# PEER down-projection of the second token tile: half of the output columns moved from TensorE/PSUM to a running sum on VectorE in SBUF

A Trainium2 kernel in raw Bass, reviewed for correctness before it was run.

## The reference

~~~python
import math
import jax, jax.numpy as jnp
from jax import lax
import numpy as np
D_MODEL = 2048
BATCH = 1
SEQ = 256
DEPTH = 1
N_META = 16
RWKV_HEAD = 64
RWKV_HEADS = D_MODEL // RWKV_HEAD
RWKV_DIM = RWKV_HEADS * RWKV_HEAD
DECAY_LORA = 96
ICL_LORA = 96
GATE_LORA = 256
DECAY_SCALE = math.exp(-0.5)
GN_EPS = 64e-5
POOL_WINDOWS = (2, 4, 8, 16)
POOL_GROUPS = len(POOL_WINDOWS)
POOL_DIM = D_MODEL // 2
POOL_GROUP_DIM = POOL_DIM // POOL_GROUPS
N_BRANCHES = 2
RWKV_SPLITS = (RWKV_DIM, RWKV_DIM, RWKV_DIM, DECAY_LORA, ICL_LORA, GATE_LORA)
RWKV_COLS = sum(RWKV_SPLITS)
IN_COLS = RWKV_COLS + POOL_DIM + N_BRANCHES * D_MODEL
PEER_HEADS = 8
PEER_TOPK = 16
N_KEYS = 128
N_EXPERTS = N_KEYS * N_KEYS
PEER_KEY_DIM = 256
PEER_HALF = PEER_KEY_DIM // 2
PEER_BLOCK = 128
DN_ALPHA = (2.0 * DEPTH) ** 0.25
DN_BETA = (8.0 * DEPTH) ** -0.25
LN_EPS = 1e-5
kernel_name = 'hybrid_rwkv7_pool_peer_deepnorm'
def layer_norm(x, g, b):
    xf = x.astype(jnp.float32)
    mu = jnp.mean(xf, axis=-1, keepdims=True)
    var = jnp.mean(jnp.square(xf - mu), axis=-1, keepdims=True)
    return ((xf - mu) * lax.rsqrt(var + LN_EPS) * g + b).astype(x.dtype)
def token_shift(u):
    return jnp.pad(u[:, :-1], ((0, 0), (1, 0), (0, 0)))
def rwkv7_scan(r, w, k, v, kk, a):
    def step(S, inp):
        r_t, w_t, k_t, v_t, kk_t, a_t = inp
        sa = jnp.einsum('bhij,bhj->bhi', S, -kk_t)
        S = (S * w_t[:, :, None, :]
             + sa[..., None] * (kk_t * a_t)[:, :, None, :]
             + v_t[..., None] * k_t[:, :, None, :])
        y_t = jnp.einsum('bhij,bhj->bhi', S, r_t)
        return S, y_t
    B, T, H, N = r.shape
    xs = tuple(jnp.moveaxis(z, 1, 0) for z in (r, w, k, v, kk, a))
    S0 = jnp.zeros((B, H, N, N), jnp.float32)
    _, y = lax.scan(step, S0, xs)
    return jnp.moveaxis(y, 0, 1)
def rwkv7_branch(p, mu_shift, w0, w_w2, a0, w_a2, w_g2, k_k, k_a, r_k, gn_g, gn_b):
    B, T, _ = p.shape
    pf = p.astype(jnp.float32)
    pf = pf + (token_shift(pf) - pf) * mu_shift
    cuts = np.cumsum(RWKV_SPLITS)[:-1].tolist()
    r, k, v, wl, al, gl = jnp.split(pf, cuts, axis=-1)
    decay = jnp.exp(-DECAY_SCALE * jax.nn.sigmoid(w0 + jnp.tanh(wl) @ w_w2))
    a = jax.nn.sigmoid(a0 + al @ w_a2)
    g = jax.nn.sigmoid(gl) @ w_g2
    heads = lambda z: z.reshape(B, T, RWKV_HEADS, RWKV_HEAD)
    kk = heads(k * k_k)
    kk = kk / jnp.maximum(jnp.linalg.norm(kk, axis=-1, keepdims=True), 1e-12)
    k = k * (1.0 + (a - 1.0) * k_a)
    r_h, k_h, v_h, a_h, w_h = heads(r), heads(k), heads(v), heads(a), heads(decay)
    y = rwkv7_scan(r_h, w_h, k_h, v_h, kk, a_h)
    ym = jnp.mean(y, axis=-1, keepdims=True)
    yv = jnp.mean(jnp.square(y - ym), axis=-1, keepdims=True)
    y = ((y - ym) * lax.rsqrt(yv + GN_EPS)).reshape(B, T, RWKV_DIM) * gn_g + gn_b
    bonus = jnp.sum(r_h * k_h * r_k, axis=-1, keepdims=True) * v_h
    y = (y + bonus.reshape(B, T, RWKV_DIM)) * g
    return y.astype(p.dtype)
def causal_pool_minus_identity(u, window):
    T = u.shape[1]
    c = jnp.pad(jnp.cumsum(u, axis=1), ((0, 0), (1, 0), (0, 0)))
    t = jnp.arange(T)
    lo = jnp.maximum(t + 1 - window, 0)
    cnt = jnp.minimum(t + 1, window).astype(jnp.float32)
    return (c[:, 1:] - c[:, lo]) / cnt[None, :, None] - u
def pool_branch(u, w_pool, pool_scale):
    B, T, _ = u.shape
    ug = u.astype(jnp.float32).reshape(B, T, POOL_GROUPS, POOL_GROUP_DIM)
    pooled = jnp.stack([causal_pool_minus_identity(ug[:, :, gi], win)
                        for gi, win in enumerate(POOL_WINDOWS)], axis=2)
    mixed = jnp.einsum('btgc,gcd->btgd', pooled, w_pool).reshape(B, T, POOL_DIM)
    return (mixed * pool_scale).astype(u.dtype)
def peer_ffn(h, w_q, sub_keys, u_table, v_table):
    B, T, D = h.shape
    xt = h.reshape(B * T, D)
    n = xt.shape[0]
    q = (xt @ w_q).reshape(n, PEER_HEADS, 2, PEER_HALF)
    s = jnp.einsum('nhpc,pkc->nhpk', q, sub_keys).astype(jnp.float32)
    sv, si = lax.top_k(s, PEER_TOPK)
    cand = (sv[:, :, 0, :, None] + sv[:, :, 1, None, :]).reshape(n, PEER_HEADS, PEER_TOPK * PEER_TOPK)
    cand_idx = (si[:, :, 0, :, None] * N_KEYS + si[:, :, 1, None, :]).reshape(n, PEER_HEADS, PEER_TOPK * PEER_TOPK)
    top_s, pos = lax.top_k(cand, PEER_TOPK)
    experts = jnp.take_along_axis(cand_idx, pos, axis=-1)
    gates = jax.nn.softmax(top_s, axis=-1)
    n_pad = (-n) % PEER_BLOCK
    xb = jnp.pad(xt, ((0, n_pad), (0, 0))).reshape(-1, PEER_BLOCK, D)
    eb = jnp.pad(experts, ((0, n_pad), (0, 0), (0, 0))).reshape(-1, PEER_BLOCK, PEER_HEADS, PEER_TOPK)
    gb = jnp.pad(gates, ((0, n_pad), (0, 0), (0, 0))).reshape(-1, PEER_BLOCK, PEER_HEADS, PEER_TOPK)
    def block(args):
        xblk, eblk, gblk = args
        u = u_table[eblk]
        act = jax.nn.gelu(jnp.einsum('nd,nhkd->nhk', xblk, u).astype(jnp.float32), approximate=False) * gblk
        v = v_table[eblk]
        return jnp.einsum('nhk,nhkd->nd', act.astype(v.dtype), v)
    out = lax.map(block, (xb, eb, gb)).reshape(-1, D)[:n]
    return out.reshape(B, T, D).astype(h.dtype)
def setup_inputs(seed: int = 0) -> dict:
    key = jax.random.key(seed)
    ks = iter(jax.random.split(key, 40))
    nrm = lambda shape, scale: jax.random.normal(next(ks), shape, jnp.float32) * scale
    uni = lambda shape, lo, hi: jax.random.uniform(next(ks), shape, jnp.float32, lo, hi)
    L, D = DEPTH, D_MODEL
    return {
        'x': nrm((BATCH, SEQ, D), 1.0),
        'meta_tokens': nrm((N_META, D), 1.0),
        'ln_in_g': 1.0 + nrm((D,), 0.05),
        'ln_in_b': nrm((D,), 0.05),
        'w_in': nrm((L, D, IN_COLS), D ** -0.5),
        'mu_shift': uni((L, RWKV_COLS), 0.0, 1.0),
        'w0': uni((L, RWKV_DIM), -4.0, 2.0),
        'w_w2': nrm((L, DECAY_LORA, RWKV_DIM), DECAY_LORA ** -0.5),
        'a0': nrm((L, RWKV_DIM), 0.5),
        'w_a2': nrm((L, ICL_LORA, RWKV_DIM), ICL_LORA ** -0.5),
        'w_g2': nrm((L, GATE_LORA, RWKV_DIM), GATE_LORA ** -0.5),
        'k_k': 0.85 + nrm((L, RWKV_DIM), 0.05),
        'k_a': 1.0 + nrm((L, RWKV_DIM), 0.05),
        'r_k': nrm((L, RWKV_HEADS, RWKV_HEAD), 0.1),
        'gn_g': 1.0 + nrm((L, RWKV_DIM), 0.05),
        'gn_b': nrm((L, RWKV_DIM), 0.05),
        'w_pool': nrm((L, POOL_GROUPS, POOL_GROUP_DIM, POOL_GROUP_DIM), POOL_GROUP_DIM ** -0.5),
        'pool_scale': 1.0 + nrm((L, POOL_DIM), 0.1),
        'b_gate': nrm((L, N_BRANCHES, D), 0.1),
        'w_branch_a': nrm((L, RWKV_DIM, D), RWKV_DIM ** -0.5),
        'w_branch_b': nrm((L, POOL_DIM, D), POOL_DIM ** -0.5),
        'w_out': nrm((L, D, D), DN_BETA * D ** -0.5),
        'ln1_g': 1.0 + nrm((L, D), 0.05),
        'ln1_b': nrm((L, D), 0.05),
        'w_q_peer': nrm((L, D, PEER_HEADS * PEER_KEY_DIM), D ** -0.5),
        'sub_keys': nrm((L, 2, N_KEYS, PEER_HALF), PEER_HALF ** -0.5),
        'u_table': nrm((L, N_EXPERTS, D), D ** -0.5),
        'v_table': nrm((L, N_EXPERTS, D), DN_BETA),
        'ln2_g': 1.0 + nrm((L, D), 0.05),
        'ln2_b': nrm((L, D), 0.05),
    }
def reference(x, meta_tokens, ln_in_g, ln_in_b, w_in, mu_shift, w0, w_w2, a0, w_a2, w_g2,
              k_k, k_a, r_k, gn_g, gn_b, w_pool, pool_scale, b_gate, w_branch_a, w_branch_b,
              w_out, ln1_g, ln1_b, w_q_peer, sub_keys, u_table, v_table, ln2_g, ln2_b):
    B = x.shape[0]
    meta = jnp.broadcast_to(meta_tokens[None].astype(x.dtype), (B, N_META, D_MODEL))
    h = layer_norm(jnp.concatenate([meta, x], axis=1), ln_in_g, ln_in_b)
    T = h.shape[1]
    for l in range(DEPTH):
        p = h @ w_in[l]
        p_rwkv = p[..., :RWKV_COLS]
        p_pool = p[..., RWKV_COLS:RWKV_COLS + POOL_DIM]
        p_gate = p[..., RWKV_COLS + POOL_DIM:].reshape(B, T, N_BRANCHES, D_MODEL)
        ya = rwkv7_branch(p_rwkv, mu_shift[l], w0[l], w_w2[l], a0[l], w_a2[l], w_g2[l],
                          k_k[l], k_a[l], r_k[l], gn_g[l], gn_b[l])
        yb = pool_branch(p_pool, w_pool[l], pool_scale[l])
        gate = jax.nn.sigmoid(p_gate + b_gate[l])
        merged = gate[:, :, 0] * (ya @ w_branch_a[l]) + gate[:, :, 1] * (yb @ w_branch_b[l])
        h = layer_norm(DN_ALPHA * h + merged @ w_out[l], ln1_g[l], ln1_b[l])
        h = layer_norm(DN_ALPHA * h + peer_ffn(h, w_q_peer[l], sub_keys[l], u_table[l], v_table[l]),
                       ln2_g[l], ln2_b[l])
    return h[:, N_META:]
_drawn_inputs = setup_inputs
def setup_inputs(seed=0):
    import zlib
    import numpy as np
    out = dict(_drawn_inputs(seed))
    spreads = {}
    factors = {}
    for name, (base, spread) in spreads.items():
        noise = np.random.default_rng([zlib.crc32(name.encode()), seed]).standard_normal(out[name].shape)
        drawn = base * np.exp(spread * noise) if base else spread * noise
        out[name] = __import__('jax').numpy.asarray(drawn.astype(out[name].dtype))
    for name, factor in factors.items():
        out[name] = (out[name] * factor).astype(out[name].dtype)
    return out
~~~

## The kernel before

This version passed the check below.

Parts that the change does not touch are left out, as marked.

~~~python
import concourse.bass as bass
from concourse import mybir
from contextlib import ExitStack
import numpy as np
F32 = mybir.dt.float32
I32 = mybir.dt.int32
U32 = mybir.dt.uint32
F32R = mybir.dt.float32r
ALU = mybir.AluOpType
ACT = mybir.ActivationFunctionType
AX = mybir.AxisListType
P = 128
D = 2048
KT = D // P
META = 16
SEQ = 256
T = META + SEQ
TT = SEQ // P
HEAD = 64
PAIRS = D // P
CH = 64
NCH = 5
TP = NCH * CH
PAD = TP - T
DECAY_LORA = ICL_LORA = 96
GATE_LORA = 256
DECAY = float(np.exp(-0.5))
GN_EPS = 64e-5
LN_EPS = 1e-5
LORA0 = 3 * D
POOL0 = LORA0 + DECAY_LORA + ICL_LORA + GATE_LORA
POOL_DIM = D // 2
POOL_WINDOWS = (2, 4, 8, 16)
GATE0 = POOL0 + POOL_DIM
HEADS = 8
TOPK = 16
N_KEYS = 128
ALPHA = 2.0 ** 0.25
LEVELS = 6
C_ID, C_IOTA, NKEPT = 0, 128, 144
C_ONES, C_SCAN, C_SU, C_IU, C_M1, C_IST, C_LEV = 0, 128, 448, 512, 576, 640, 704
C_CEN = C_LEV + 64 * LEVELS
C_BLK = C_CEN + 64
NCONST = C_BLK + 2
HALF = CH // 2
ROW_ALIGN = 512
# ... lines 47 to 70 left out
NRAW, NVEC = 12, 19
class Core:
    def __init__(self, nc, ctx):
        self.nc, self.ctx, self.sems = nc, ctx, []
    def sem(self, name, kept=False):
        s = self.nc.alloc_semaphore(name)
# ... lines 77 to 82 left out
    def sb(self, name, shape, dt=F32, ctx=None, side="left", align=32):
        return (ctx or self.ctx).enter_context(self.nc.sbuf_tensor(name, shape, dt, side=side, align_bytes=align))
    def ps(self, name, shape, ctx):
        return ctx.enter_context(self.nc.psum_tensor(name, shape, F32))
    def open_weights(self, w, ctx):
# ... lines 88 to 91 left out
        W, A, B = (x.rearrange("(k p) c -> p k c", p=P) for x in (w["w_in"][0], w["w_branch_a"][0], w["w_branch_b"][0]))
# ... lines 93 to 149 left out
def front_stage(k, w):
    nc = k.nc
    with ExitStack() as ctx:
# ... lines 153 to 173 left out
        PIECES = ((0, 0), (0, 1), (1, 0), (1, 1), (0, 2), (1, 2), (0, 3), (1, 3))
        QK, HK = KT // 4, KT // 2
        block = ctx.enter_context(nc.Block())
        @block.sync
        def _(sp):
# ... lines 179 to 186 left out
            for n, (dst, g) in enumerate(((gam, "ln_in_g"), (bet, "ln_in_b"))):
                sp.wait_ge(s_hT, 2 + PIECES.index((n, 3)))
                sp.dma_start(dst, row_broadcast(w[g])).then_inc(s_wide, 16)
            for g in range(3, 6):
                k.load_half(sp, g)
            sp.wait_ge(s_const, 16)
        @block.gpsimd
        def _(pool):
            mu = w["mu_shift"][0, 0:3 * D].rearrange("(r c) -> r c", c=P)
            nc.gpsimd.memset(raw[:], 0.0).then_inc(s_zero, 1)
            nc.gpsimd.memset(k.mu_lora[:], 0.0).then_inc(s_zero, 1)
            pool.wait_ge(s_zero, 2)
            rows = [mu] + [w[n][0].rearrange("(r c) -> r c", c=P) for n in ("w0", "a0", "k_k", "k_a")]
            rows += [w["r_k"][0].rearrange("(r two) c -> r (two c)", two=2)]
# ... lines 201 to 203 left out
            for r in rows:
                done = 0
                while done < r.shape[0]:
                    n = min(r.shape[0] - done, P - at % P)
                    pool.dma_start(raw[at % P:at % P + n, at // P, :], r[done:done + n, :]).then_inc(s_raw, 16)
                    done, at = done + n, at + n
            for i, (c0, n) in enumerate(k.lora_tiles):
                pool.dma_start(k.mu_lora[0:n, i:i + 1], w["mu_shift"][0, c0:c0 + n].rearrange("(n a) -> n a", a=1)).then_inc(s_raw, 16)
        n_dma = 10 + len(k.lora_tiles)
        @block.tensor
        def _(pe):
# ... lines 215 to 243 left out
            def quarter_ready(g):
                pe.wait_ge(s_hT, 1 + TT * (g + 1))
                pe.wait_ge(s_wsplit, g + 1)
            for g in range(2):
# ... lines 248 to 268 left out
        def _(act):
# ... lines 270 to 286 left out
            for n, (t, q) in enumerate(PIECES):
# ... lines 288 to 292 left out
                for j in range(4):
                    kt = 4 * q + j
                    ins = nc.scalar.activation(turned[t][:, kt, :], tp[(n + 1) % 3][:, j * P:(j + 1) * P], ACT.Identity,
                                               scale=gb[:, kt:kt + 1], bias=gb[:, KT + kt:KT + kt + 1])
                ins.then_inc(s_ev, 1)
            round_lora(3)
            for g in range(3):
# ... lines 300 to 319 left out
        def _(dve):
# ... lines 321 to 331 left out
            def centre(i):
                x, n = tiles[i]
                dve.wait_ge(s_rstd, i + 1)
                v.tensor_scalar(x, x, mv[0:n, i, 0:1], rs[0:n, i, 1:2], ALU.subtract, ALU.mult).then_inc(s_h, 1)
            def rounded(n):
                t, q = PIECES[n]
# ... lines 338 to 394 left out
            def residual(g, op, t):
                v.tensor_tensor(k.h[:, t, :], k.h[:, t, :], g, op)
            dve.wait_ge(s_wide, 32)
            dve.wait_ge(s_turn, 1 + 4 * TT)
            residual(gam, ALU.mult, 0)
            mix(0)
# ... lines 401 to 407 left out
ORDER = (
# ... lines 409 to 420 left out
STAGE = {"ahead": -1, "sp": 0, "cv": 0, "f": 0, "e": 0, "kn": 1, "lw": 1, "la": 1, "lg": 1, "ex": 1, "nm": 1, "nr": 1, "bo": 1, "ab": 1,
         "gr": 2, "rb": 2, "lo": 2, "Z": 2, "T": 2, "yf": 2, "t": 2,
         "r": 3, "u": 3, "s": 3, "yc": 3, "gv": 3, "ge": 3, "gy": 3}
WINDOWS_AT = ((1, 0), (1, 2))
GATES = 4
STREAM = ("ahead", "sp", "f", "e")
def rwkv_stage(k, w):
    nc = k.nc
    with ExitStack() as ctx:
# ... lines 430 to 432 left out
        HK = KT // 2
# ... lines 434 to 500 left out
        @block.gpsimd
        def _(pool):
            for t in (*r, *kx, *v, sg, am):
                nc.gpsimd.memset(t[:, 0:PAD], 0.0).then_inc(q["zero"], 1)
# ... lines 505 to 716 left out
        def _(dve):
# ... lines 718 to 825 left out
            def s_(c, p, par):
                if c < NCH - 1:
# ... lines 828 to 832 left out
                    else:
                        ins = n.tensor_scalar(new, s_ps, end, None, ALU.mult)
                    ins.then_inc(q["S"], 1)
                    d()
                    if p == PAIRS - 1 and c in (2, 3):
# ... lines 838 to 862 left out
            window(7)
def norm_variance(nc, stats, mv, rs):
    nc.vector.drain()
    nc.vector.bn_aggr(mv, stats)
# ... lines 867 to 870 left out
def norm_refine(nc, rs):
# ... lines 872 to 877 left out
    nc.vector.drain()
def norm_centre(nc, out, x, mv, gamma):
    return nc.vector.scalar_tensor_tensor(out=out, in0=x, scalar=mv[:, 0:1], in1=gamma, op0=ALU.subtract, op1=ALU.mult)
def norm_scale(nc, x, rs, beta):
    return nc.vector.scalar_tensor_tensor(out=x, in0=x, scalar=rs[:, 2:3], in1=beta, op0=ALU.mult, op1=ALU.add)
def quarter(c):
    return slice(c * 512, (c + 1) * 512)
def row_broadcast(v):
    return v.rearrange("(a d) -> a d", a=1).to_broadcast((P, D))
def merge_stage(k, w):
    nc = k.nc
    groups = len(POOL_WINDOWS)
    with ExitStack() as ctx:
        HK = KT // 2
        parts = [(n, h) for n, kts in enumerate((KT, KT, KT, KT // 2)) for h in range(kts // HK)]
        PARTS = len(parts)
# ... lines 894 to 915 left out
        def _(pe):
            def tile(m, n, xs, between=None):
                hs = [j for j, (o, _) in enumerate(parts) if o == n]
                for j in hs:
# ... lines 920 to 949 left out
        def _(act):
            for m in range(KT):
                for j, (n, h) in enumerate(parts):
# ... lines 953 to 958 left out
                    if n < 2 and h == 1:
                        wait(act, s_done, m - 1)
                        act.wait_ge(k.s_used, g + 1)
                        nc.scalar.activation(gt[m % 2][:, n, :], ps[m % 2][n][:, 0:SEQ], ACT.Sigmoid,
                                             bias=k.vec[:, V_BG0 + n, m:m + 1]).then_inc(s_gate, 1)
                    if m == 0 and j == 3:
                        for y in range(2 * groups):
                            act.wait_ge(s_mix, y // 2 * 2 + 2)
# ... lines 967 to 971 left out
        def _(dve):
# ... lines 973 to 976 left out
            for m in range(KT):
                for j, (n, h) in enumerate(parts):
                    g = first + m * PARTS + j
                    if first + GATES + 1 <= g + 3 < last:
                        k.rest_half(dve, g + 3)
                    if j == 0 and m:
                        keep(m - 1)
                    if m == 0 and j == 3:
                        for y in range(2 * groups):
                            dve.wait_ge(s_yb_high, y // 2 * 2 + 2)
                            v.scalar_tensor_tensor(out=k.ybT[:, y, :].bitcast(F32R), in0=mixed(y), scalar=k.pool_scale[:, y:y + 1],
                                                   in1=k.ybT_high[:, y, :], op0=ALU.mult, op1=ALU.subtract).then_inc(s_yb, 1)
                    if n == 2 and h == 1:
                        dve.wait_ge(s_gate, 2 * m + 2)
                        dve.wait_ge(k.s_used, g + 1)
# ... lines 992 to 998 left out
def residual(k, x, ps):
    return k.nc.vector.scalar_tensor_tensor(out=x, in0=x, scalar=ALPHA, in1=ps, op0=ALU.mult, op1=ALU.add)
def exps(k, act, h, t):
    act.wait_ge(k.s_shift, 2 * h + t + 1)
# ... lines 1003 to 1017 left out
def route(k, dve, h, t):
# ... lines 1019 to 1026 left out
    best16(v, lambda _: tv[:], lambda _: ti[:], lambda _: cand[:].rearrange("p a b -> p (a b)"), lambda _: k.cand2[:], range(1))
    v.tensor_scalar(pij[:, 0], ti[:], 4, None, ALU.logical_shift_right)
    v.tensor_scalar(pij[:, 1], ti[:], 15, None, ALU.bitwise_and)
    v.tensor_tensor(k.gates[:, t, h, :], tv[:], tv[:, 0:1].to_broadcast((P, TOPK)), ALU.subtract).then_inc(k.s_shift, 1)
    d()
# ... lines 1032 to 1044 left out
def out_stage(k, w):
    nc = k.nc
    NB, QK = D // 512, KT // 4
    QUARTERS = 4 * NB
    with ExitStack() as ctx:
# ... lines 1050 to 1063 left out
        GB = slice(P, P + 2)
        W = w["w_out"][0].rearrange("(k p) c -> p k c", p=P)
# ... lines 1066 to 1068 left out
        def _(sp):
            for g in range(2, QUARTERS):
                n, q4 = divmod(g, 4)
                wait(sp, s_split, g - 1)
                sp.dma_start(raw[g % 2][:], W[:, q4 * QK:(q4 + 1) * QK, quarter(n)]).then_inc(s_w[g % 2], 16)
                if g == 3:
                    sp.dma_start(k.keys[:], w["sub_keys"][0].rearrange("s k c -> k s c")).then_inc(s_key_in, 16)
# ... lines 1076 to 1079 left out
                if g in (7, 8):
                    dst, src = ((k.gam, "ln1_g"), (k.bet, "ln1_b"))[g - 7]
                    sp.dma_start(dst[:], row_broadcast(w[src][0])).then_inc(k.s_gb, 16)
                if g in (11, 13):
# ... lines 1084 to 1088 left out
        def _(pe):
# ... lines 1090 to 1097 left out
            def turn(c):
                pe.wait_ge(s_ev, TT * c + 1)
                if c == 1:
                    pe.wait_ge(s_key, 2)
# ... lines 1102 to 1115 left out
            for kh in range(QK):
                (pe.wait_ge(s_first, kh + 1) if kh < QK - 1 else pe.wait_ge(s_split, 1))
                for t in range(TT):
                    mm = part(0, 0, t, kh)
            mm.then_inc(s_used, 1)
            for g in range(1, QUARTERS - 4):
                n, q4 = divmod(g, 4)
                pe.wait_ge(s_split, g + 1)
                for t in range(TT):
                    if q4 == 0 and n > 1:
                        pe.wait_ge(s_ev, TT * (n - 2) + t + 1)
                    mm = whole(n, q4, t)
                    if q4 == 3 and t == 0:
                        mm.then_inc(s_mm, 1)
                if q4 < 3:
                    mm.then_inc(s_used, 1)
                else:
                    mm.then_inc(s_mm, 1)
                if g == 4:
# ... lines 1135 to 1137 left out
                    nc.tensor.transpose(tp[0][:, 2 * P:2 * P + 2 * KT], vec_raw, ident[0:2 * KT, 0:2 * KT]).then_inc(s_key_turn, 1)
                if n and q4 == 1:
                    turn(n - 1)
                if n and q4 == 3:
                    query(n - 1)
            last = NB - 1
            for q4 in range(4):
                pe.wait_ge(s_split, 4 * last + q4 + 1)
                if q4 == 0:
                    pe.wait_ge(s_ev, TT * (last - 2) + 1)
                mm = whole(last, q4, 0)
                if q4 == 1:
# ... lines 1150 to 1152 left out
            turn(last)
            pe.wait_ge(s_ev, TT * (last - 2) + 2)
            part(last, 0, 1, 0)
            query(last).then_inc(s_qmm, 1)
# ... lines 1157 to 1163 left out
            part(last, 0, 1, 2)
            pe.wait_ge(s_ev, TT * (last - 1) + 1)
            pe.wait_ge(s_pair, 1)
            pe.wait_ge(s_side, 1)
# ... lines 1168 to 1176 left out
        def _(act):
            def rounded(g):
                if g >= 4:
                    n, q4 = divmod(g - 4, 4)
                    (act.wait_ge(s_used, 3 * n + q4 + 1) if q4 < 3 else act.wait_ge(s_mm, TT * n + 2))
                act.wait_ge(s_w[g % 2], 16 * (g // 2) + 16)
                nc.scalar.copy(wh[g % 4][:].bitcast(F32R), raw[g % 2][:]).then_inc(s_round, 1)
# ... lines 1184 to 1187 left out
            for kh in range(QK):
                ins = nc.scalar.copy(wh[0][:, kh, :].bitcast(F32R), raw[0][:, kh, :])
                (ins.then_inc(s_first_round, 1) if kh < QK - 1 else ins.then_inc(s_round, 1))
            def turned(c):
                act.wait_ge(s_tp, c + 1)
# ... lines 1193 to 1216 left out
            for i in range(2):
                ins = nc.scalar.activation(k.sc[:, 0, i, :], score[i], ACT.Copy, scale=k.rs[:, 0, 2:3])
            ins.then_inc(k.s_s, 1)
            exps(k, act, 0, 0)
        @block.vector
        def _(dve):
# ... lines 1223 to 1225 left out
            def evacuate(n, t):
                dve.wait_ge(s_mm, TT * n + t + 1)
                x = k.h[:, t, quarter(n)]
                residual(k, x, ps[n % 2][t][:]).then_inc(s_ev, 1)
            def first_tile():
                x = lambda c: k.h[:, 0, quarter(c)]
                evacuate(NB - 1, 0)
                nc.vector.drain()
                nc.vector.bn_stats(k.stats[:, 0, NB - 1, :], x(NB - 1))
                norm_variance(nc, k.stats[:, 0], k.mv[:, 0], k.rs[:, 0]).then_inc(s_var, 1)
                nc.vector.tensor_scalar(pair[:, 0:1], k.mv[:, 0, 0:1], -1.0, None, ALU.mult)
                dve.wait_ge(s_rt, 1)
                norm_refine(nc, k.rs[:, 0])
                nc.vector.tensor_tensor(pair[:, 1:2], k.rs[:, 0, 0:1], k.rs[:, 0, 2:3], ALU.mult).then_inc(s_rstd, 1)
                dve.wait_ge(k.s_gb, 32)
                dve.wait_ge(s_tp, 4)
                norm_centre(nc, x(0), x(0), k.mv[:, 0], k.gam[:, quarter(0)])
                dve.wait_ge(s_pair_turn, 1)
                nc.vector.tensor_copy(pair_t, ps[0][1][0:2, 0:P]).then_inc(s_pair, 1)
                norm_centre(nc, x(1), x(1), k.mv[:, 0], k.gam[:, quarter(1)])
                nc.vector.drain()
                for c in range(2):
                    norm_scale(nc, x(c), k.rs[:, 0], k.bet[:, quarter(c)])
            for kh in range(QK):
                (dve.wait_ge(s_first_round, kh + 1) if kh < QK - 1 else dve.wait_ge(s_round, 1))
                rest_bits(nc.vector, wt[0][:, kh, :], raw[0][:, kh, :], wh[0][:, kh, :]).then_inc(s_first if kh < QK - 1 else s_split, 1)
            for g in range(1, 7):
                rest(g)
            for n in range(NB - 1):
                for t in range(TT):
                    evacuate(n, t)
                nc.vector.drain()
                for t in range(TT):
                    nc.vector.bn_stats(k.stats[:, t, n, :], k.h[:, t, quarter(n)])
                for g in range(4 * n + 7, min(4 * n + 11, QUARTERS)):
                    rest(g)
            first_tile()
            route(k, dve, 0, 0)
def route_peer_stage(k, w, out):
    nc = k.nc
    RU, RV, RD, UNIT = 6, 5, 8, 4
    AHEAD = 3
    TAIL = UNIT
    SLOTS = TT * HEADS * TOPK
    UNITS = SLOTS // UNIT
    PER_HEAD = TOPK // UNIT
    PER_TILE = UNITS // TT
    CLOSER = PER_TILE + 8
    with ExitStack() as ctx:
        sb = lambda name, shape, dt=F32: k.sb(name, shape, dt, ctx=ctx)
        gsum, grec = sb("gate_sum", [P, 1]), sb("gate_rsum", [P, 1])
        ur = [k.sb(f"up_rows{i}", [P, D], ctx=ctx, align=ROW_ALIGN) for i in range(RU)]
        vr = [k.sb(f"down_rows{i}", [P, D], ctx=ctx, align=ROW_ALIGN) for i in range(RV)]
        dg = [sb(f"diagonal{i}", [P, P]) for i in range(RD)]
        dots, weights = sb("dots", [P, SLOTS]), sb("weights", [P, SLOTS])
        aid = sb("alpha_identity", [P, P])
        gam, bet, stats, mv, rs = k.gam, k.bet, k.stats, k.mv, k.rs
        y, rows = (k.third[:, i * KT // 2:(i + 1) * KT // 2, :].rearrange("p k c -> p (k c)") for i in range(2))
        pick = sb("row_of_two", [2, 2, P])
        acc0, late = k.bank[0:4], k.bank[4:8]
        acc, pq, pk = (acc0, late), late[0:2], late[2:4]
        s_tp, s_tc, s_h, s_h0 = k.sem("peer_turn"), k.sem("peer_turned"), k.sem("ln1_second"), k.sem("ln1_first")
        s_qmm, s_q, s_smm, s_s = k.sem("route_q_mm"), k.sem("route_q"), k.sem("route_s_mm"), k.s_s
        s_scored, s_idx, s_exp, s_gate = k.s_scored, k.s_idx, k.s_exp, k.sem("route_gate")
        s_var1, s_rt1 = k.sem("ln1_second_var"), k.sem("ln1_second_root")
        s_u = [k.sem(f"up_arrived{i}") for i in range(RU)]
        s_v = [k.sem(f"down_arrived{i}") for i in range(RV)]
        s_dot, s_gelu, s_weight, s_diag, s_added = k.sem("peer_dot"), k.sem("peer_gelu"), k.sem("peer_weight"), k.sem("peer_diag"), k.sem("peer_added")
        s_tail = k.sem("peer_tail")
        s_pick, s_row, s_wide = k.sem("row_pick"), k.sem("ln2_row"), k.sem("ln2_wide")
        WIDE_MM, WIDE_COPY = (PER_TILE - 8, PER_TILE - 4), (PER_TILE - 4, PER_TILE)
        s_aid, s_gb, s_var, s_root, s_norm, s_out = k.sem("peer_aid"), k.sem("ln2_rows"), k.sem("peer_var"), k.sem("peer_root"), k.sem("peer_norm"), k.sem("peer_out")
        ident = k.kept[:, C_ID:C_ID + P]
        def behind(u):
            return min(max(UNIT * (u + 1) - (2 * UNIT - min(max(u + 1 - CLOSER, 0), UNIT)), 0), SLOTS)
        def due(u):
            return range(behind(u - 1), behind(u))
        def last(t, c):
            return SLOTS // TT * (t + 1) - 1 - (TAIL if t and c > 1 else 0)
        def place(n):
            t, rest = divmod(n, HEADS * TOPK)
            return t, rest // TOPK, rest % TOPK
        WRITE = ((0, 1, 2, 3), (2, 3, 0, 1))
        block = ctx.enter_context(nc.Block())
        @block.sync
        def _(sp):
            for h in range(3, HEADS):
                sp.wait_ge(s_qmm, 2 * (h - 3) + 2)
                for i in range(2):
                    k.load_query(sp, w, h, i)
            sp.wait_ge(s_qmm, 2 * max(range(2, HEADS, 3)) + 2)
            for i, n in enumerate(("ln2_g", "ln2_b")):
                sp.dma_start(rows[i:i + 1, :], w[n]).then_inc(s_gb, 16)
            for t in range(TT):
                for i, c in enumerate(WRITE[t]):
                    sp.wait_ge(s_norm, 4 * t + i + 1)
                    sp.dma_start(out[0, t * P:(t + 1) * P, quarter(c)], y[:, quarter(c)]).then_inc(s_out, 16)
            sp.wait_ge(s_out, 16 * 4 * TT)
        @block.gpsimd
        def _(pool):
            for u in range(UNITS + 1):
                for i in range(UNIT):
                    if u < UNITS:
                        n = UNIT * u + i
                        t, h, j = place(n)
                        if j == 0:
                            pool.wait_ge(s_idx, 2 * h + t + 1)
                        if n >= RU:
                            pool.wait_ge(s_dot, n - RU + 1)
                        pool.indirect_dma_start(ur[n % RU][:], None, w["u_table"][0],
                                                bass.IndirectOffsetOnAxis(ap=k.idx[:, t, h, j:j + 1], axis=0)).then_inc(s_u[n % RU], 16)
                    for n in due(u)[len(due(u)) * i // UNIT:len(due(u)) * (i + 1) // UNIT]:
                        t, h, j = place(n)
                        if n >= RV:
                            pool.wait_ge(s_added, n - RV + 1)
                        pool.indirect_dma_start(vr[n % RV][:], None, w["v_table"][0],
                                                bass.IndirectOffsetOnAxis(ap=k.idx[:, t, h, j:j + 1], axis=0)).then_inc(s_v[n % RV], 16)
        @block.tensor
        def _(pe):
            def query(h, part, parts):
                for m in range(2 * KT * part // parts, 2 * KT * (part + 1) // parts):
                    i, kt = divmod(m, KT)
                    if kt == 0:
                        pe.wait_ge(k.s_query_w[h % 3], 32 * (h // 3) + 32)
                        pe.wait_ge(s_q, 2 * h - 1 + i)
                    mm = nc.tensor.matmul(pq[i][:, 0:SEQ], k.query_part(h, i, kt), k.h1T[:, kt, :], start=(kt == 0), stop=(kt == KT - 1))
                    if kt == KT - 1:
                        mm.then_inc(s_qmm, 1)
            def score(h, where=range(TT)):
                for i in range(2):
                    if h:
                        pe.wait_ge(s_q, 2 * h + i + 1)
                        pe.wait_ge(s_s, 2 * h)
                    for t in where:
                        mm = nc.tensor.matmul(pk[i][:, t * P:(t + 1) * P], k.qT[i][:, t * P:(t + 1) * P], k.kT[:, i, :], start=True, stop=True)
                mm.then_inc(s_smm, 1)
            def begin():
                for n in range(4):
                    nc.tensor.matmul(late[n][:], aid[:], k.h[:, 1, n * 512:(n + 1) * 512], start=True, stop=False, skip_group_check=True)
            def second_head(t):
                for i in range(2):
                    pe.wait_ge(k.s_query_w[1], 32)
                    if t:
                        pe.wait_ge(s_q, i + 1)
                    for kt in range(KT):
                        if i == 0 and t == 0 and kt % 4 == 0:
                            pe.wait_ge(s_tc, kt // 4 + 1)
                        mm = nc.tensor.matmul(pq[i][:, t * P:(t + 1) * P], k.query_part(1, i, kt), k.h1T[:, kt, t * P:(t + 1) * P],
                                              start=(kt == 0), stop=(kt == KT - 1))
                    if t:
                        mm.then_inc(s_qmm, 1)
            def widen(i):
                if i == 0:
                    pe.wait_ge(s_gb, 32)
                    pe.wait_ge(s_pick, 2)
                    pe.wait_ge(s_q, 2 * HEADS)
                    pe.wait_ge(s_s, 2 * HEADS)
                else:
                    pe.wait_ge(s_wide, 4)
                for c in range(4):
                    nc.tensor.matmul(late[c][:], pick[:, i, :], rows[0:2, quarter(c)], start=True, stop=True).then_inc(s_row, 1)
            def second_query(q4):
                pe.wait_ge(s_tc, 4 + q4 + 1)
# ... lines 1389 to 1405 left out
                turn(1, q4)
                if q4:
                    second_query(q4 - 1)
            second_query(3)
            pe.wait_ge(s_q, 2)
            score(0, (1,))
            second_head(1)
            score(1)
            for u in range(UNITS):
                if u == PER_TILE:
                    pe.wait_ge(s_wide, 8)
                    pe.wait_ge(s_aid, 1)
                    begin()
                for i in range(UNIT):
                    n = UNIT * u + i
                    t = n // (HEADS * TOPK)
                    pe.wait_ge(s_v[n % RV], 16 * (n // RV) + 16)
                    pe.wait_ge(s_diag, n + 1)
                    for c in range(4 if n < SLOTS - TAIL else 2):
                        mm = nc.tensor.matmul(acc[t][c][:], dg[n % RD][:], vr[n % RV][:, quarter(c)], start=(n == 0),
                                              stop=(n == last(t, c)), skip_group_check=True)
                        if n == SLOTS - 1:
                            mm.then_inc(s_tail, 1)
                    if n < SLOTS - 1:
                        mm.then_inc(s_added, 1)
                    h = u // PER_HEAD + AHEAD
                    if u == 0:
                        query(2, i, UNIT)
                    elif u < PER_HEAD:
                        query(h, n - UNIT, TOPK - UNIT)
                    elif h < HEADS:
                        query(h, n % TOPK, TOPK)
                if u in WIDE_MM:
                    widen(WIDE_MM.index(u))
                h, r = divmod(u - PER_HEAD - 1, PER_HEAD)
                if r == 0 and 2 <= h + AHEAD < HEADS:
                    score(h + AHEAD)
        @block.scalar
        def _(act):
# ... lines 1445 to 1449 left out
            def scores(h, t):
# ... lines 1451 to 1453 left out
                for i in range(2):
                    ins = nc.scalar.copy(k.sc[:, t, i, :], pk[i][:, t * P:(t + 1) * P])
                ins.then_inc(s_s, 1)
            def turned(t):
                for q4 in range(4):
# ... lines 1459 to 1469 left out
            def diagonal(u):
                act.wait_ge(s_weight, u + 1)
                for n in range(UNIT * u, UNIT * (u + 1)):
                    if n >= RD:
                        act.wait_ge(s_added, n - RD + 1)
                    nc.scalar.activation(dg[n % RD][:], ident, ACT.Copy, scale=weights[:, n:n + 1]).then_inc(s_diag, 1)
            turned(0)
            act.wait_ge(s_var1, 1)
# ... lines 1478 to 1480 left out
            for u in range(UNITS):
                g, r = divmod(u, PER_HEAD)
                if u == 1:
                    exps(k, act, 0, 1)
                if r > 1 and g + 1 < HEADS:
                    exps(k, act, g + 1, r - 2)
                if 1 <= u <= CLOSER:
                    diagonal(u - 1)
                if r == 2 and g + 2 < HEADS:
                    query(g + 2)
                act.wait_ge(s_dot, UNIT * u + UNIT)
                x = dots[:, UNIT * u:UNIT * (u + 1)]
                nc.scalar.activation(x, x, ACT.Gelu).then_inc(s_gelu, 1)
                if u == 0:
# ... lines 1495 to 1499 left out
                if u in WIDE_COPY:
                    i = WIDE_COPY.index(u)
                    for c in range(4):
                        act.wait_ge(s_row, 4 * i + c + 1)
                        nc.scalar.copy((gam, bet)[i][:, quarter(c)], late[c][:]).then_inc(s_wide, 1)
                if u == PER_TILE + 4:
                    root(0)
                if r == 3 and g + 2 < HEADS:
                    scores(g + 2, 0)
                    scores(g + 2, 1)
            root(1)
        @block.vector
        def _(dve):
            v, d = nc.vector, nc.vector.drain
            v.tensor_scalar(aid[:], ident, ALPHA, None, ALU.mult).then_inc(s_aid, 1)
            for i in range(2):
                v.tensor_copy(pick[:, i, :], ident[0:2, i:i + 1].to_broadcast((2, P))).then_inc(s_pick, 1)
            def gate(h, t):
                dve.wait_ge(s_exp, 2 * h + t + 1)
                v.tensor_reduce(gsum[:], k.gates[:, t, h, :], AX.X, ALU.add)
                d()
                v.reciprocal(grec[:], gsum[:])
                d()
                v.tensor_scalar(k.gates[:, t, h, :], k.gates[:, t, h, :], grec[:], None, ALU.mult).then_inc(s_gate, 1)
            def dot(n):
                dve.wait_ge(s_u[n % RU], 16 * (n // RU) + 16)
                v.tensor_tensor_reduce(ur[n % RU][:], ur[n % RU][:], k.h[:, n // (HEADS * TOPK), :], 1.0, 0.0, ALU.mult, ALU.add,
                                       dots[:, n:n + 1]).then_inc(s_dot, 1)
            def weigh(u):
                t, h, j = place(UNIT * u)
                dve.wait_ge(s_gelu, u + 1)
                dve.wait_ge(s_gate, 2 * h + t + 1)
                v.tensor_tensor(weights[:, UNIT * u:UNIT * (u + 1)], dots[:, UNIT * u:UNIT * (u + 1)], k.gates[:, t, h, j:j + UNIT],
                                ALU.mult).then_inc(s_weight, 1)
            def second_norm(c):
                x = lambda c: k.h[:, 1, quarter(c)]
                norm_scale(nc, x(c), rs[:, 1], bet[:, quarter(c)]).then_inc(s_h, 1)
                if c < 3:
                    norm_centre(nc, x(c + 1), x(c + 1), mv[:, 1], gam[:, quarter(c + 1)])
                    d()
            def finish(part):
                if part == 0:
                    dve.wait_ge(s_added, HEADS * TOPK)
                    dve.wait_ge(s_wide, 8)
                    for c in range(4):
                        residual(k, k.h[:, 0, quarter(c)], acc[0][c][:])
                    d()
                    for c in range(4):
                        v.bn_stats(stats[:, 0, c, :], k.h[:, 0, quarter(c)])
                    norm_variance(nc, stats[:, 0], mv[:, 0], rs[:, 0]).then_inc(s_var, 1)
                    return
                if part == 1:
                    dve.wait_ge(s_root, 1)
                    norm_refine(nc, rs[:, 0])
                own = WRITE[0][2 * part - 2:2 * part]
                for c in own:
                    norm_centre(nc, y[:, quarter(c)], k.h[:, 0, quarter(c)], mv[:, 0], gam[:, quarter(c)])
                d()
                for c in own:
                    norm_scale(nc, y[:, quarter(c)], rs[:, 0], bet[:, quarter(c)]).then_inc(s_norm, 1)
            def tail():
                dve.wait_ge(s_out, 16 * 4)
                dve.wait_ge(s_added, SLOTS - TAIL)
                for c in range(2, 4):
                    v.tensor_copy(y[:, quarter(c)], acc[1][c][:])
                for n in range(SLOTS - TAIL, SLOTS):
                    d()
                    dve.wait_ge(s_v[n % RV], 16 * (n // RV) + 16)
                    for c in range(2, 4):
                        v.scalar_tensor_tensor(out=y[:, quarter(c)], in0=vr[n % RV][:, quarter(c)], scalar=weights[:, n:n + 1],
                                               in1=y[:, quarter(c)], op0=ALU.mult, op1=ALU.add)
                d()
                for c in range(2, 4):
                    v.bn_stats(stats[:, 1, c, :], y[:, quarter(c)])
                dve.wait_ge(s_tail, 2)
                for c in range(2):
                    v.bn_stats(stats[:, 1, c, :], acc[1][c][:])
                norm_variance(nc, stats[:, 1], mv[:, 1], rs[:, 1]).then_inc(s_var, 1)
                for c in WRITE[1]:
                    norm_centre(nc, y[:, quarter(c)], y[:, quarter(c)] if c > 1 else acc[1][c][:], mv[:, 1], gam[:, quarter(c)])
                dve.wait_ge(s_root, 2)
                norm_refine(nc, rs[:, 1])
                for c in WRITE[1]:
                    norm_scale(nc, y[:, quarter(c)], rs[:, 1], bet[:, quarter(c)]).then_inc(s_norm, 1)
            for c in range(2, 4):
                norm_centre(nc, k.h[:, 0, quarter(c)], k.h[:, 0, quarter(c)], mv[:, 0], gam[:, quarter(c)])
            d()
            for c in range(2, 4):
                norm_scale(nc, k.h[:, 0, quarter(c)], rs[:, 0], bet[:, quarter(c)]).then_inc(s_h0, 1)
            x = k.h[:, 1, quarter(3)]
            residual(k, x, late[3][:])
            d()
            v.bn_stats(stats[:, 1, 3, :], x)
            norm_variance(nc, stats[:, 1], mv[:, 1], rs[:, 1]).then_inc(s_var1, 1)
            x = k.h[:, 1, quarter(0)]
            norm_centre(nc, x, x, mv[:, 1], gam[:, quarter(0)])
            dve.wait_ge(s_rt1, 1)
            norm_refine(nc, rs[:, 1])
            for c in range(4):
                second_norm(c)
            gate(0, 0)
            for u in range(UNITS):
                g, r = divmod(u, PER_HEAD)
                for i in range(UNIT):
                    dot(UNIT * u + i)
                    if i == 0 and u:
                        weigh(u - 1)
                if u == 0:
                    route(k, dve, 0, 1)
                if u == 1:
                    gate(0, 1)
                if g + 1 < HEADS:
                    if r == 1:
                        route(k, dve, g + 1, 0)
                    if r == 2:
                        gate(g + 1, 0)
                        route(k, dve, g + 1, 1)
                    if r == 3:
                        gate(g + 1, 1)
                if PER_TILE + 4 <= u < PER_TILE + 7:
                    finish(u - PER_TILE - 4)
            weigh(UNITS - 1)
            tail()
def program(nc, w, out):
    ctx = ExitStack()
    with ctx:
# ... lines 1626 to 1628 left out
        k.kept = k.sb("constants_kept", [P, NKEPT])
        k.h = k.sb("h", [P, TT, D])
        k.idx = k.sb("experts", [P, TT, HEADS, TOPK], I32)
        k.gates = k.sb("gates", [P, TT, HEADS, TOPK])
        with ExitStack() as front:
            k.const = k.sb("constants", [P, NCONST], ctx=front)
# ... lines 1635 to 1651 left out
            merged = ExitStack()
            with ExitStack() as pool:
                k.pool_mix = k.sb("pool_mix", [P, len(POOL_WINDOWS), 2, 2 * P], ctx=pool, side="right")
            k.mT = k.sb("mergedT", [P, KT, SEQ], ctx=merged, side="right")
            k.mT_high = k.sb("mergedT_high", [P, KT, SEQ], ctx=merged, side="right")
# ... lines 1657 to 1666 left out
_INS = ["x", "meta_tokens", "ln_in_g", "ln_in_b", "w_in", "mu_shift", "w0", "w_w2", "a0", "w_a2", "w_g2", "k_k", "k_a", "r_k",
        "gn_g", "gn_b", "w_pool", "pool_scale", "b_gate", "w_branch_a", "w_branch_b", "w_out", "ln1_g", "ln1_b", "w_q_peer",
        "sub_keys", "u_table", "v_table", "ln2_g", "ln2_b"]
def kernel(**inputs):
# ... lines 1671 to 1677 left out
    w = {n[3:]: nc.dram_tensor(n, a.shape, _mybir.dt.from_np(a.dtype), kind="ExternalInput").ap() for n, a in arrays.items()}
    out = nc.dram_tensor("out", (1, SEQ, D), F32, kind="ExternalOutput").ap()
# ... lines 1680 to 1683 left out
~~~

## The change

For the second token tile, TensorE now accumulates only output quarters 0 and 1 in PSUM. VectorE accumulates quarters 2 and 3 in SBUF, multiplying each gathered `v_table` row by its weight and adding it to `shared`. The buffer reuses the upper half of `rows`, is seeded with `ALPHA * h`, and is advanced one row after each `dot` of the following unit. A new semaphore `s_shared` keeps the gather ring from overwriting a row that VectorE still needs. The special tail for the last unit shrinks to four more `share` calls.

~~~diff
--- before.py
+++ after.py
@@ -1264,9 +1264,8 @@
 def route_peer_stage(k, w, out):
     nc = k.nc
     RU, RV, RD, UNIT = 6, 5, 8, 4
     AHEAD = 3
-    TAIL = UNIT
     SLOTS = TT * HEADS * TOPK
     UNITS = SLOTS // UNIT
     PER_HEAD = TOPK // UNIT
     PER_TILE = UNITS // TT
@@ -1290,9 +1289,11 @@
         s_var1, s_rt1 = k.sem("ln1_second_var"), k.sem("ln1_second_root")
         s_u = [k.sem(f"up_arrived{i}") for i in range(RU)]
         s_v = [k.sem(f"down_arrived{i}") for i in range(RV)]
         s_dot, s_gelu, s_weight, s_diag, s_added = k.sem("peer_dot"), k.sem("peer_gelu"), k.sem("peer_weight"), k.sem("peer_diag"), k.sem("peer_added")
-        s_tail = k.sem("peer_tail")
+        s_tail, s_shared = k.sem("peer_tail"), k.sem("peer_shared")
+        half = SLOTS // TT
+        shared = rows[:, 2 * 512:D].rearrange("p (c d) -> p c d", d=512)
         s_pick, s_row, s_wide = k.sem("row_pick"), k.sem("ln2_row"), k.sem("ln2_wide")
         WIDE_MM, WIDE_COPY = (PER_TILE - 8, PER_TILE - 4), (PER_TILE - 4, PER_TILE)
         s_aid, s_gb, s_var, s_root, s_norm, s_out = k.sem("peer_aid"), k.sem("ln2_rows"), k.sem("peer_var"), k.sem("peer_root"), k.sem("peer_norm"), k.sem("peer_out")
         ident = k.kept[:, C_ID:C_ID + P]
@@ -1300,9 +1301,9 @@
             return min(max(UNIT * (u + 1) - (2 * UNIT - min(max(u + 1 - CLOSER, 0), UNIT)), 0), SLOTS)
         def due(u):
             return range(behind(u - 1), behind(u))
         def last(t, c):
-            return SLOTS // TT * (t + 1) - 1 - (TAIL if t and c > 1 else 0)
+            return half * (t + 1) - 1
         def place(n):
             t, rest = divmod(n, HEADS * TOPK)
             return t, rest // TOPK, rest % TOPK
         WRITE = ((0, 1, 2, 3), (2, 3, 0, 1))
@@ -1337,8 +1338,10 @@
                     for n in due(u)[len(due(u)) * i // UNIT:len(due(u)) * (i + 1) // UNIT]:
                         t, h, j = place(n)
                         if n >= RV:
                             pool.wait_ge(s_added, n - RV + 1)
+                        if n - RV >= half:
+                            pool.wait_ge(s_shared, n - RV - half + 1)
                         pool.indirect_dma_start(vr[n % RV][:], None, w["v_table"][0],
                                                 bass.IndirectOffsetOnAxis(ap=k.idx[:, t, h, j:j + 1], axis=0)).then_inc(s_v[n % RV], 16)
         @block.tensor
         def _(pe):
@@ -1359,9 +1362,9 @@
                     for t in where:
                         mm = nc.tensor.matmul(pk[i][:, t * P:(t + 1) * P], k.qT[i][:, t * P:(t + 1) * P], k.kT[:, i, :], start=True, stop=True)
                 mm.then_inc(s_smm, 1)
             def begin():
-                for n in range(4):
+                for n in range(2):
                     nc.tensor.matmul(late[n][:], aid[:], k.h[:, 1, n * 512:(n + 1) * 512], start=True, stop=False, skip_group_check=True)
             def second_head(t):
                 for i in range(2):
                     pe.wait_ge(k.s_query_w[1], 32)
@@ -1420,9 +1423,9 @@
                     n = UNIT * u + i
                     t = n // (HEADS * TOPK)
                     pe.wait_ge(s_v[n % RV], 16 * (n // RV) + 16)
                     pe.wait_ge(s_diag, n + 1)
-                    for c in range(4 if n < SLOTS - TAIL else 2):
+                    for c in range(2 if t else 4):
                         mm = nc.tensor.matmul(acc[t][c][:], dg[n % RD][:], vr[n % RV][:, quarter(c)], start=(n == 0),
                                               stop=(n == last(t, c)), skip_group_check=True)
                         if n == SLOTS - 1:
                             mm.then_inc(s_tail, 1)
@@ -1530,8 +1533,15 @@
                 dve.wait_ge(s_gelu, u + 1)
                 dve.wait_ge(s_gate, 2 * h + t + 1)
                 v.tensor_tensor(weights[:, UNIT * u:UNIT * (u + 1)], dots[:, UNIT * u:UNIT * (u + 1)], k.gates[:, t, h, j:j + UNIT],
                                 ALU.mult).then_inc(s_weight, 1)
+            def share(n):
+                d()
+                dve.wait_ge(s_v[n % RV], 16 * (n // RV) + 16)
+                for c in range(2):
+                    ins = v.scalar_tensor_tensor(out=shared[:, c], in0=vr[n % RV][:, quarter(2 + c)], scalar=weights[:, n:n + 1],
+                                                 in1=shared[:, c], op0=ALU.mult, op1=ALU.add)
+                ins.then_inc(s_shared, 1)
             def second_norm(c):
                 x = lambda c: k.h[:, 1, quarter(c)]
                 norm_scale(nc, x(c), rs[:, 1], bet[:, quarter(c)]).then_inc(s_h, 1)
                 if c < 3:
@@ -1557,27 +1567,20 @@
                 d()
                 for c in own:
                     norm_scale(nc, y[:, quarter(c)], rs[:, 0], bet[:, quarter(c)]).then_inc(s_norm, 1)
             def tail():
+                for n in range(SLOTS - UNIT, SLOTS):
+                    share(n)
+                d()
+                for c in range(2):
+                    v.bn_stats(stats[:, 1, 2 + c, :], shared[:, c])
                 dve.wait_ge(s_out, 16 * 4)
-                dve.wait_ge(s_added, SLOTS - TAIL)
-                for c in range(2, 4):
-                    v.tensor_copy(y[:, quarter(c)], acc[1][c][:])
-                for n in range(SLOTS - TAIL, SLOTS):
-                    d()
-                    dve.wait_ge(s_v[n % RV], 16 * (n // RV) + 16)
-                    for c in range(2, 4):
-                        v.scalar_tensor_tensor(out=y[:, quarter(c)], in0=vr[n % RV][:, quarter(c)], scalar=weights[:, n:n + 1],
-                                               in1=y[:, quarter(c)], op0=ALU.mult, op1=ALU.add)
-                d()
-                for c in range(2, 4):
-                    v.bn_stats(stats[:, 1, c, :], y[:, quarter(c)])
                 dve.wait_ge(s_tail, 2)
                 for c in range(2):
                     v.bn_stats(stats[:, 1, c, :], acc[1][c][:])
                 norm_variance(nc, stats[:, 1], mv[:, 1], rs[:, 1]).then_inc(s_var, 1)
                 for c in WRITE[1]:
-                    norm_centre(nc, y[:, quarter(c)], y[:, quarter(c)] if c > 1 else acc[1][c][:], mv[:, 1], gam[:, quarter(c)])
+                    norm_centre(nc, y[:, quarter(c)], shared[:, c - 2] if c > 1 else acc[1][c][:], mv[:, 1], gam[:, quarter(c)])
                 dve.wait_ge(s_root, 2)
                 norm_refine(nc, rs[:, 1])
                 for c in WRITE[1]:
                     norm_scale(nc, y[:, quarter(c)], rs[:, 1], bet[:, quarter(c)]).then_inc(s_norm, 1)
@@ -1599,12 +1602,18 @@
                 second_norm(c)
             gate(0, 0)
             for u in range(UNITS):
                 g, r = divmod(u, PER_HEAD)
+                if u == PER_TILE:
+                    dve.wait_ge(s_wide, 8)
+                    for c in range(2):
+                        v.tensor_scalar(shared[:, c], k.h[:, 1, quarter(2 + c)], ALPHA, None, ALU.mult)
                 for i in range(UNIT):
                     dot(UNIT * u + i)
                     if i == 0 and u:
                         weigh(u - 1)
+                    if u > PER_TILE:
+                        share(UNIT * (u - 1) + i)
                 if u == 0:
                     route(k, dve, 0, 1)
                 if u == 1:
                     gate(0, 1)
~~~

## The check

The check is the build for the chip, then a run in the instruction-level simulator with its race detector on. The run must end, and the outputs must be finite and agree with the reference within bounds. The ways it can end:

A. it passes
B. a data race: two accesses to the same memory (SBUF, PSUM or DRAM) that nothing orders, a PSUM bank conflict among them
C. a semaphore race: a wait that different increments can meet, or an increment or clear that is not ordered with a wait and can change what the wait sees
D. deadlock or hang: instructions wait on each other for ever, whether the build finds the cycle, the simulator stops, or the run times out
E. NaN or inf turns up in an output or on the way
F. wrong values: finite, but they differ from the reference by more than the check allows
G. a read of memory that was never written or still holds another tile's data, or an access out of bounds
H. the build refuses the kernel: no space, an operand or instruction that the hardware rules do not allow, or a check of the builder such as low-precision accumulation
I. the chip stops the program with an error

## The review, before the run

Constants: SLOTS = 256, UNIT = 4, UNITS = 64, PER_HEAD = 4, PER_TILE = 32, CLOSER = 40, half = 128, RU = 6, RV = 5.

**Seeding `shared` (least trust).** `shared` is columns 1024 to 2047 of `rows`, which also holds the ln2 rows that `widen` reads. The seed must therefore follow both `widen` calls, and the guard is `dve.wait_ge(s_wide, 8)`. For memory this is correct. The order is the `rows` DMA, `s_gb`, the PE matmuls, `s_row`, the ScalarE copies, `s_wide`, then VectorE.

The question is when `s_wide` can reach 8. The only visible increments are in ScalarE's loop under `if u in WIDE_COPY`, with WIDE_COPY = (28, 32). Trip 28 brings the count to 4 and trip 32 brings it to 8.

In trip 32 ScalarE's steps before that block include:
- `if 1 <= u <= CLOSER: diagonal(u - 1)` runs `diagonal(31)`, which begins with `act.wait_ge(s_weight, 32)`.
- `act.wait_ge(s_dot, UNIT * u + UNIT)` needs 132.

VectorE's side: when it enters trip 32 it has run dots 0 to 127 and `weigh(0)` to `weigh(30)`. So `s_dot` = 128 and `s_weight` = 31. `weigh(31)` and dots 128 to 131 are in VectorE's own trip 32, after the new block `if u == PER_TILE: dve.wait_ge(s_wide, 8)`.

VectorE therefore waits for `s_wide` 8 while it stands at 4, and ScalarE waits for `s_weight` 32 while it stands at 31. Neither can move.

No other engine breaks the cycle:
- TensorE needs the diagonals of rows 124 to 127, and `s_wide` 8 at its own trip 32.
- Pool stops at up-row 134, which needs `s_dot` 129.
- SP waits on `s_norm`.

The older waits on `s_wide` 8 did not close this loop. `finish(0)` runs at the end of VectorE's trip 36, and TensorE's `begin()` comes after all the first tile's rows. In ScalarE's loop body the left-out lines after `if u == 0:` stand after the blocked wait.

**Rest of the change, supposing the seed came after trip 32's dots and `weigh(31)`.**
- `s_shared`: trips 33 to 63 share rows 128 to 251 and the tail shares 252 to 255, so 128 increments. Pool's largest wait is 255 − 5 − 128 + 1 = 123. Safe.
- Gather ring: row n waits for `s_added` n − 4, and for `share(n − 5)` once n − 5 ≥ 128. Both readers of a slot finish before it is overwritten.
- `share(m)` against Pool: with a lag of 8, Pool needs `s_dot` ≥ m + 3 before v-row m, and VectorE has m + 5 dots by then. With a lag of 4 the need is smaller. No further cycle here.
- `finish(0)`, `root(0)` and `finish(1)` at trips 36 and 37: the rows that `share` needs there depend only on earlier diagonals. Safe.
- Same-engine hazards: `share` opens with `d()`, which covers `weigh`'s write of `weights`, the seed and the previous `share`. A `d()` precedes `bn_stats` on `shared`.
- PSUM: `begin()` opens only late[0:2], and the loop adds with `range(2 if t else 4)`. `start=(n == 0)` is false for t = 1, and `stop` falls at n = 255. `s_tail` gets two increments for its wait of 2.
- Shapes: `rows` is [P, 2048], the slice is [P, 1024] and each `shared[:, c]` is [P, 512]. `shared[:, c - 2]` pairs with quarters 2 and 3.
- `y` is rewritten only after `dve.wait_ge(s_out, 16 * 4)`.
- Numerics: fp32 multiply-add in row order with the ALPHA seed, as the old tail did for four rows. No concern.

Everything before VectorE's trip 32 is unchanged, so no race or value fault should show before the stop.

A 2%, B 1%, C 1%, D 93%, E 0.5%, F 1%, G 0.5%, H 0.5%, I 0.5%

Forecast: D

## The result

The version deadlocked.

~~~text
DeadlockException: Deadlock detected!
simulate(): machine quiescent with 25 timeline(s) still parked — deadlock:
  core 0 I-16646: parked on SemWait { wait: SyncWait { sync_type: semaphore, id: 172, ant_name: Some("peer_norm"), wait_mode: sem_ge_imm, wait_value: Some(1), wait_reg: None }, receive_overhead_ns: 0 }
  core 0 I-17704: parked on SemWait { wait: SyncWait { sync_type: semaphore, id: 158, ant_name: Some("peer_dot"), wait_mode: sem_ge_imm, wait_value: Some(129), wait_reg: None }, receive_overhead_ns: 8 }
  core 0 I-20028: parked on DeviceAcquire { device: Engine { engine: PE, component: WAIT_STAGE }, role: OTHER, parts: DeviceParts { mask: 65535, mode: 0 } }
  core 0 I-20028: parked on SemWait { wait: SyncWait { sync_type: semaphore, id: 161, ant_name: Some("peer_diag"), wait_mode: sem_ge_imm, wait_value: Some(125), wait_reg: None }, receive_overhead_ns: 29 }
  core 0 I-20029: parked on DeviceAcquire { device: Engine { engine: PE, component: WAIT_STAGE }, role: OTHER, parts: DeviceParts { mask: 65535, mode: 0 } }
  core 0 I-20030: parked on DeviceAcquire { device: Engine { engine: PE, component: WAIT_STAGE }, role: OTHER, parts: DeviceParts { mask: 65535, mode: 0 } }
  core 0 I-20031: parked on DeviceAcquire { device: Engine { engine: PE, component: WAIT_STAGE }, role: OTHER, parts: DeviceParts { mask: 65535, mode: 0 } }
  core 0 I-20033: parked on DeviceAcquire { device: Engine { engine: PE, component: WAIT_STAGE }, role: OTHER, parts: DeviceParts { mask: 65535, mode: 0 } }
  core 0 I-21065: parked on SemWait { wait: SyncWait { sync_type: semaphore, id: 160, ant_name: Some("peer_weight"), wait_mode: sem_ge_imm, wait_value: Some(32), wait_reg: None }, receive_overhead_ns: 4 }
  core 0 I-22565: parked on SemWait { wait: SyncWait { sync_type: semaphore, id: 167, ant_name: Some("ln2_wide"), wait_mode: sem_ge_imm, wait_value: Some(8), wait_reg: None }, receive_overhead_ns: 7 }
  core 0 I-22566: parked on DeviceAcquire { device: Engine { engine: DVE, component: WAIT_STAGE }, role: OTHER, parts: DeviceParts { mask: 65535, mode: 0 } }
  core 0 I-22568: parked on DeviceAcquire { device: Engine { engine: DVE, component: WAIT_STAGE }, role: OTHER, parts: DeviceParts { mask: 65535, mode: 0 } }
  core 0 I-22570: parked on DeviceAcquire { device: Engine { engine: DVE, component: WAIT_STAGE }, role: OTHER, parts: DeviceParts { mask: 65535, mode: 0 } }
  core 0 I-23739: parked on DeviceAcquire { device: Engine { engine: DVE, component: WAIT_STAGE }, role: OTHER, parts: DeviceParts { mask: 65535, mode: 0 } }
  Core 0: ACT waits for DVE, DVE waits for ACT.
[cut]
~~~

## The repair

A later version passed the same check. Against the failing version:

~~~diff
--- before.py
+++ after.py
@@ -1597,26 +1597,26 @@
             x = k.h[:, 1, quarter(0)]
             norm_centre(nc, x, x, mv[:, 1], gam[:, quarter(0)])
             dve.wait_ge(s_rt1, 1)
             norm_refine(nc, rs[:, 1])
             for c in range(4):
                 second_norm(c)
             gate(0, 0)
             for u in range(UNITS):
                 g, r = divmod(u, PER_HEAD)
-                if u == PER_TILE:
-                    dve.wait_ge(s_wide, 8)
-                    for c in range(2):
-                        v.tensor_scalar(shared[:, c], k.h[:, 1, quarter(2 + c)], ALPHA, None, ALU.mult)
                 for i in range(UNIT):
                     dot(UNIT * u + i)
                     if i == 0 and u:
                         weigh(u - 1)
+                    if (u, i) == (PER_TILE + 1, 0):
+                        dve.wait_ge(s_wide, 8)
+                        for c in range(2):
+                            v.tensor_scalar(shared[:, c], k.h[:, 1, quarter(2 + c)], ALPHA, None, ALU.mult)
                     if u > PER_TILE:
                         share(UNIT * (u - 1) + i)
                 if u == 0:
                     route(k, dve, 0, 1)
                 if u == 1:
                     gate(0, 1)
                 if g + 1 < HEADS:
                     if r == 1:
                         route(k, dve, g + 1, 0)
~~~

## Which parts matter

Each of these was run through the same check:

- only the part of the repair at lines 1606 to 1609 (from `if u == PER_TILE:`) of the failing version: gave wrong values ("output 0 (1, 256, 2048): relative error 5.234e-01 (under 2e-2 is asked for); farthest at (0, 218, 1838): -0.034123849123716354 for -4.708258152008057")
- only the part of the repair at lines 1614 to 1614 (from `if u > PER_TILE:`) of the failing version: deadlocked, as before

## Why

The fault is where the new block stands in VectorE's unit loop. At the top of trip 32 (`u == PER_TILE`), VectorE executes `dve.wait_ge(s_wide, 8)` and then seeds `shared`. The calls `dot(UNIT * u + i)` and `weigh(u - 1)` of that same trip come after it.

Code order on VectorE:
- By the end of trip 31 it has run dots 0 to 127 and `weigh(0)` to `weigh(30)`. That gives `s_dot` = 128 and `s_weight` = 31.
- In trip 32 comes the wait for `s_wide` 8, then `dot(128)`, then `weigh(31)`, then dots 129 to 131.

Code order on ScalarE in trip 32:
- `diagonal(u - 1)` is `diagonal(31)`, which starts with `act.wait_ge(s_weight, u + 1)`, here 32.
- Then `act.wait_ge(s_dot, UNIT * u + UNIT)`, here 132.
- Only then does `if u in WIDE_COPY:` make the second group of four increments of `s_wide`. WIDE_COPY is (28, 32), so trip 28 left the count at 4.

VectorE therefore waits for increments that ScalarE makes later in its trip 32. ScalarE is stopped earlier in that trip, waiting for `weigh(31)`, which VectorE has not reached. The report shows both ends: `peer_weight` with wait value 32, `ln2_wide` with wait value 8, and "ACT waits for DVE, DVE waits for ACT."

The other semaphore waits shown follow from this cycle:
- `peer_dot` at 129 is Pool before up-row 134, since 134 − 6 + 1 = 129.
- `peer_diag` at 125 is TensorE at row 124, which needs the first diagonal of `diagonal(31)`.
- `peer_norm` at 1 is SP waiting to write the first output quarter.

The repair moves the same wait and seed to `(u, i) == (PER_TILE + 1, 0)`, after `dot(132)` and `weigh(32)` and just before `share(128)`. By then VectorE has released ScalarE's trip 32: `s_weight` has passed 32 and `s_dot` has passed 132. `weigh(32)` needs the Gelu of ScalarE's trip 32, which stands before the copies, so it adds no new cycle. This is a cure. The seed is still written before the first `share`.

The runs of parts separate the two halves:
- Adding the later block while keeping the early one deadlocked as before, so removing the early wait is what ends the hang.
- Removing the early block alone let the run end, but with relative error 5.234e-01. The seed was gone, so `shared` began from whatever `rows` held. The farthest element, token 218 and column 1838, is in the second tile and in quarter 3, one of the two quarters that `shared` carries.

Both halves are needed. The remaining changes, such as `s_shared`, the shorter `begin()` and the new `tail()`, are the same in the passing version and have no part in the hang.

By the code, moving the block only past `weigh(31)` in trip 32 would not suffice, because ScalarE also needs `s_dot` 132 before the copies. The earliest place in that loop that avoids this cycle is after `dot(131)` (not run).

No run settles whether the wait on `s_wide` is still needed at its new place. `diagonal(31)` already waits for `s_added` up to 120, which TensorE reaches in its trip 29, after `widen(1)`. A version that seeds without the wait was not run; the run without the early block made its first `share` without it and was reported as wrong values, not as a race.

## On a chip

The same hang would occur on a chip, because the two waits can never be met whatever the timing, and the execute would be expected to end in a timeout. This rests on the code and on the Trainium skill's "Debugging Trainium Hangs", which names an unsatisfiable set of semaphore waits as a cause of kernel hangs; no run on a chip is shown.

## The review in hindsight

The forecast and its cause were both right. The deciding step was to ask "when `s_wide` can reach 8" rather than only whether the wait protects the memory. The review called the guard correct for memory and then placed both engines in trip 32 with real counts: "So `s_dot` = 128 and `s_weight` = 31."

Its stops for ScalarE (32), Pool (129) and the row 124 diagonal all appear in the report. It also recorded ScalarE's second condition, `s_dot` 132, which rules out a repair that moves the block only past `weigh(31)`.

Its check of the rest assumed a seed "after trip 32's dots and `weigh(31)`", the order that the repair uses, and that version passed. It did not ask whether `s_added` already orders TensorE's reads of `rows` before the first `share`; the outcome does not depend on that.

## What to carry to other kernels

When a change adds a wait to one engine's loop, find the instruction that makes the last needed increment. Then list every wait ahead of it in the other engine's program, and check that whatever they need from the first engine, directly or through a third engine, comes before its new wait. A wait can guard the right memory and still hang when it stands ahead of work from its own trip that the other engine needs first. When moving such a block, keep the initialisation it contains: here, deleting the early block ended the hang but gave wrong values.
